# A change to a kernel

A Trainium2 kernel in raw Bass. Each change is traced through the code before it is run; then its result is given, and at the end why.

## The inputs

From the reference program:

~~~python
D_MODEL = 2048
BATCH = 1
SEQ = 256
DEPTH = 1
ALPHA = (2.0 * DEPTH) ** 0.25
BETA = (8.0 * DEPTH) ** -0.25
LN_EPS = 1e-5
RMS_EPS = 1e-5
SSD_D_INNER = 2 * D_MODEL
SSD_HEAD_DIM = 64
SSD_N_HEADS = SSD_D_INNER // SSD_HEAD_DIM
SSD_N_GROUPS = 8
SSD_HEADS_PER_GROUP = SSD_N_HEADS // SSD_N_GROUPS
SSD_D_STATE = 128
SSD_CONV_W = 4
SSD_CONV_DIM = SSD_D_INNER + 2 * SSD_N_GROUPS * SSD_D_STATE
SSD_CHUNK = 128
GLA_N_HEADS = 4
GLA_D_KEY = D_MODEL // 2
GLA_D_VALUE = D_MODEL
GLA_HEAD_K = GLA_D_KEY // GLA_N_HEADS
GLA_HEAD_V = GLA_D_VALUE // GLA_N_HEADS
GLA_GATE_RANK = 16
GLA_GATE_NORMALIZER = 16.0
GLA_CHUNK = 64
D_FF = 4 * D_MODEL
IN_SPLIT_SIZES = (SSD_D_INNER, SSD_CONV_DIM, SSD_N_HEADS, GLA_D_KEY, GLA_D_KEY, GLA_D_VALUE, GLA_D_VALUE, GLA_GATE_RANK, D_MODEL, D_MODEL)
D_IN_PROJ = SSD_D_INNER + SSD_CONV_DIM + SSD_N_HEADS + 2 * GLA_D_KEY + 2 * GLA_D_VALUE + GLA_GATE_RANK + 2 * D_MODEL
_first_inputs = first_inputs
DEPTH_2 = 2
GRID_W = 64
def setup_inputs(seed=0):
    out = dict(first_inputs(seed))
    for name, value in second_inputs(seed + 1).items():
        if name != "x":
            out[name + "_2"] = value
    return out
def setup_inputs(seed=0):
    import zlib
    import numpy as np
    out = dict(_drawn_inputs(seed))
    spreads = {}
    factors = {'norm_pre_2': 4.485,
     'norm_post_2': 6.879,
     'a_q_norm_2': 8.0,
     'a_k_norm_2': 8.0,
     'b_q_norm_2': 8.0,
     'b_kv_norm_2': 8.0,
     'c_rpb_2': 8.0}
    for name, (base, spread) in spreads.items():
        noise = np.random.default_rng([zlib.crc32(name.encode()), seed]).standard_normal(out[name].shape)
        drawn = base * np.exp(spread * noise) if base else spread * noise
        out[name] = __import__('jax').numpy.asarray(drawn.astype(out[name].dtype))
    for name, factor in factors.items():
        out[name] = (out[name] * factor).astype(out[name].dtype)
    return out
~~~

## The kernel

This version passes the check below. Parts that the changes do not touch are left out, as marked.

~~~python
from contextlib import ExitStack
import numpy as np
import concourse.bass as bass
import concourse.mybir as mybir
F32 = mybir.dt.float32
F32R = mybir.dt.float32r
ALU = mybir.AluOpType
ACT = mybir.ActivationFunctionType
AX = mybir.AxisListType.X
P = 128
S = 256
NT = S // P
D = 2048
KT = D // P
QK = 2
BLK = 512
NB = D // BLK
RAW_RING = 4
SPLIT_RING = 8
# ... lines 20 to 25 left out
SSD_IN = 2 * D
SSD_G, SSD_HG, SSD_P, SSD_N = 8, 8, 64, 128
SSD_H = SSD_G * SSD_HG
# ... lines 29 to 34 left out
GLA_H, GLA_K, GLA_V, GLA_C, GLA_R = 4, 256, 512, 64, 16
# ... lines 36 to 38 left out
COL_XBC = SSD_IN
COL_BC = COL_XBC + SSD_IN
COL_DT = COL_XBC + SSD_IN + 2 * SSD_G * SSD_N
COL_Q = COL_DT + SSD_H
COL_K = COL_Q + GLA_H * GLA_K
COL_V = COL_K + GLA_H * GLA_K
COL_G = COL_V + D
# ... lines 46 to 51 stand in the diff
B_QL, B_KVL, B_ROPE = 512, 256, 64
GRID = 64
ROWS = S // GRID
WIN_R, WIN_C = 8, 16
# ... lines 56 to 71 left out
DR = 2 * ROWS - 1
# ... lines 73 to 115 left out
        self.number, self.first, self.weight, self.x0, self.kts, self.n = number, first, weight, x0, kts, n
        self.kind, self.info, self.every = kind, info, every
        self.half = number % 2
        self.pieces = max(1, kts // QK)
        self.per = min(QK, kts)
        self.last = first + self.pieces - 1
        self.order, self.tiles = list(range(self.pieces)), None
        self.before, self.ends, self.flush = [], False, False
        self.halved, self.own, self.turns = {}, None, {}
    def tile(self, q, k):
        n = self.order[q] * QK + k
        return self.tiles[n] if self.tiles else self.x0 + n
# ... lines 128 to 151 left out
class Beside:
    def __init__(self, stages, sides):
        self.stages, self.coming, self.running = stages, list(sides), []
    def reach(self, p, every):
        while self.coming and self.coming[0][0] <= p:
            at, name, info = self.coming.pop(0)
            self.running.append([at, at, self.stages[name](*info)])
        for one in list(self.running):
            while one[1] <= p:
                after = next(one[2], "over")
                if after == "over":
                    self.running.remove(one)
                    break
                one[1] = p + every if after is None else one[0] + after
# ... lines 166 to 172 left out
def flat(ap):
    return ap.rearrange("p a b -> p (a b)")
# ... lines 175 to 185 left out
def tokens(t):
    return slice(t * P, (t + 1) * P)
# ... lines 188 to 191 left out
def weight_at(w, col, n):
    w = w.rearrange("(k p) n -> p k n", p=P)
    kts = min(QK, w.shape[1])
    return lambda q: [w[:, q * kts:(q + 1) * kts, col:col + n]]
def schedule(i):
    blocks, sides = [], []
    def block(weight, x0, kts, n, kind, *info, every=2):
        first = blocks[-1].last + 1 if blocks else 0
        blocks.append(Block(len(blocks), first, weight, x0, kts, n, kind, info, every))
        return blocks[-1]
    def beside(b, name, *info, at=None):
        sides.append((b.first + (b.every - 1 if at is None else at), name, info))
    def edge_of(n, last):
        left = HALVED
        for b in reversed(last):
            b.own = n
            for q in range(b.pieces - 1, -1, -1):
# ... lines 209 to 212 left out
        if n < 3:
            last[-1].turns[last[-1].pieces - 1, 1] = (n, 0)
    def edge_into(n, b):
        for q in range(2 * HALVED):
            b.halved[q] = ("begin", n, q // HALVED)
# ... lines 218 to 228 stand in the diff
    for g in range(SSD_G):
        into(COL_XBC + g * BLK)
        into(COL_Z + g * BLK)
# ... lines 232 to 238 stand in the diff
    at = SSD_FIRST + SSD_G * SSD_PACE
    sides.append((at, "gla_begin", ()))
    for h in range(GLA_H):
        sides.append((at + 6 + h * GLA_PACE, "gla", (h,)))
    beside(blocks[-1], "lower", at=0)
    upper = [KT + k if k < KT else k - KT for k in range(2 * KT)]
    for h in range(NB):
        b = block(weight_at(i["w_ssd_branch"][0], h * BLK, BLK), 0, 2 * KT, BLK, "ssd_branch", h, every=1)
        b.tiles = upper
    b.order = b.order[KT // QK:] + b.order[:KT // QK]
    beside(b, "heads_o", at=0)
    b.ends = True
    for j in range(NB):
        b = block(weight_at(i["w_gla_branch"][0], j * BLK, BLK), 0, KT, BLK, "gla_branch", j)
        if j == 0:
            beside(b, "sum_begins", 0)
# ... lines 255 to 275 left out
    for l in range(LAYERS):
# ... lines 277 to 298 left out
        for col in (C2_BG, C2_Q, C2_K, C2_V, C2_G):
# ... lines 300 to 304 left out
        first = A_H + B_H
# ... lines 306 to 318 left out
def emit(nc, ctx, values, i, out):
# ... lines 320 to 331 left out
    def scratch(name, shape):
        return nc.dram_tensor(name, shape, F32, kind="Internal").ap()
    raw = sb("raw", [P, RAW_RING, QK, BLK])
    w_hi = sb("w_hi", [P, SPLIT_RING, QK, BLK], F32R)
    w_lo = sb("w_lo", [P, SPLIT_RING, QK, BLK], F32R)
    x_hi = sb("x_hi", [P, 2 * KT, S], F32R)
    x_lo = sb("x_lo", [P, 2 * KT, S], F32R)
    drained = sb("stage", [P, 2, NT, BLK])
    arena = sb("arena", [P, 14080])
    ident = sb("ident", [P, P])
    columns = sb("columns", [P, LAYERS, KT])
    bank = [ctx.enter_context(nc.psum_tensor(f"bank{b}", [P, BLK], F32)) for b in range(8)]
    class Room:
        def __init__(self, at=0):
# ... lines 346 to 353 left out
            if len(shape) == 3:
                a = a.rearrange("p (a b c) -> p a b c", a=shape[0], b=shape[1])
            return a
# ... lines 357 to 363 stand in the diff
    proj, proj2 = rows(dram["proj"]), rows(dram["proj2"])
    gated = rows(scratch("gated", [S, D]))
    heads_y = turned_scratch("heads_y", SSD_G - SSD_UPPER)
    heads_o = turned_scratch("heads_o", GLA_H)
    hidden_by_feature = [turned_scratch(f"hidden{f}", NB - 1) for f in range(FF // D)]
    by_feature = {("proj", COL_BC + j * BLK): None for j in range(2 * SSD_G * SSD_N // BLK)}
    by_feature.update({("proj", COL_Q + j * BLK): None for j in range(2 * GLA_H * GLA_K // BLK)})
    by_feature.update({("proj2", col): None for col in (C2_Q, C2_K)})
    by_feature = {at: turned_scratch(f"{at[0]}_{at[1]}", 1)[0] for at in by_feature}
    skew = scratch("skew", [C_H * DR, GRID, P])
    decays = scratch("decays", [NT * SSD_H, P])
    blocks, sides = schedule(i)
    places = [(b, q) for b in blocks for q in range(b.pieces)]
    landed = [tally(f"raw{n}_landed", 16) for n in range(RAW_RING)]
    split_hi = tally("split_hi")
    split_lo = tally("split_lo")
    summed = tally("summed")
    drain_act = tally("drain_act")
    drain_dve = tally("drain_dve")
    stored = [tally(f"stored{n}", 16) for n in range(2)]
    branch_out = [tally(f"branch{n}_out", 16) for n in range(2)]
    load = [tally(f"load{n}", 16) for n in range(4)]
# ... lines 386 to 390 left out
    columns_in = tally("columns_in", 16)
# ... lines 392 to 394 left out
    ident_in = tally("ident_in", 16)
# ... lines 396 to 401 left out
    side_out = tally("side_out", 16)
# ... lines 403 to 405 left out
    shared = stage("shared", "pe act dve pool")
# ... lines 407 to 411 left out
    edge = stage("edge")
# ... lines 413 to 418 left out
    def sent_off(c):
        return (branch_out if c.kind == "ssd_branch" else stored)[c.half][c.number]
    def last_store(b, half):
        done = [c for c in blocks[:b.number + 1] if c.half == half and c.kind in ("dram", "shared_in", "ssd_branch")]
        return done[-1] if done else None
# ... lines 424 to 435 stand in the diff
    TAB = 10
    DT, AA, CS, EC, DW, DD = 0, 2, 4, 6, 8, 9
    tab = room(TAB, SSD_H)
    tri, ones = room(P), room(P)
    t_a, t_b, t_c = room(NT, SSD_H), room(NT, SSD_H), room(NT, SSD_H)
    alog, dt_bias = room(SSD_H), room(SSD_H)
# ... lines 442 to 459 left out
    lowt = room(S)
# ... lines 461 to 465 left out
    gk = room(NT, GLA_K)
# ... lines 467 to 490 left out
    junk = drained[:, :, :, :].rearrange("p a t n -> p (a t n)")
# ... lines 492 to 540 left out
    def tensor():
        pe = nc.tensor
        def turn(b, source, n=4):
            for k in range(n):
                op = pe.transpose(bank[b][:, k * P:(k + 1) * P], source[:, k * P:(k + 1) * P], ident[:, :])
            return op
        def zeros(n):
            for _ in range(n):
                pe.matmul(bank[7][:, 0:P], drained[:, 1, 0, 0:P], drained[:, 1, 0, 0:P], start=True, stop=True)
        def at_start():
            pe.wait_ge(*start.dve["zeros"])
# ... lines 552 to 580 stand in the diff
            n2 = NT * SSD_H
            pe.matmul(bank[4][:, 0:n2], tri, flat(tab[:, AA:AA + 2, :]), start=True, stop=True)
            pe.wait_ge(*shared.pool["ones"])
# ... lines 584 to 587 left out
            pe.transpose(bank[6][:, 0:P], flat(tab[:, CS:CS + 2, :]), ident[:, :]).then_inc(*shared.pe("cst"))
# ... lines 589 to 617 left out
        def gla_head(h):
            yield GLA_STEP["gk"]
            if h == 0:
                pe.wait_ge(*load[2]["low"])
# ... lines 622 to 628 left out
            op.then_inc(*gla.pe("gk", h))
            yield GLA_STEP["cs"]
            pe.wait_ge(*gla.dve["gk", h])
# ... lines 632 to 662 left out
        def nothing(*_):
            yield
# ... lines 665 to 670 left out
        def latents(l):
            for n, at in ((1, 4), (0, 10)):
                x, _, w, tiles = la.parts[n]
# ... lines 674 to 685 left out
        def attend(key, at, q_of, k_of, value, probs, pt, gate, rotated=None):
# ... lines 687 to 732 left out
        def grouped(l, u):
# ... lines 734 to 754 left out
        def neighbour(l):
            key = (l, "c", 0)
            yield from attend(key, UNIT_STEP["scores"], lambda h: nu.qt[:, h, :], lambda h: nu.kt[:, h, :],
# ... lines 758 to 764 stand in the diff
                j = b.info[0]
                for t in range(NT):
                    if j:
# ... lines 768 to 770 left out
            if b.kind == "hidden" and b.info[1] == NB - 1:
                f, j = b.info
                for t in range(NT):
                    pe.wait_ge(*(hidden.dve["lo", f - 1, j, t] if f else edge.dve["lo", 0, 4 + t]))
                    pe.wait_ge(*drain_dve[b.number])
                    turn(4 + t, hid[:, b.half, t, :]).then_inc(*hidden.pe("turned", f, j, t))
        def factor_ready(b, q, ts):
# ... lines 778 to 799 left out
            if b.kind == "gla_branch" and b.info[0] == 0 and q % 2 == 0:
                pe.wait_ge(*merge.dve["o_lo", 2 * k + 1])
            if b.kind == "dram" and b.info[0] == "latent" and b.info[1] in (0, 2 * BLK) and q == 0:
                pe.wait_ge(*unit.dve["latent_lo", b.info[2], 1 if b.info[1] else 0, 1])
        def stream():
            beside = Beside(stages, sides)
            for b, q, ts in in_turn(blocks):
                p = b.first + q
                r = p % SPLIT_RING
# ... lines 809 to 811 left out
                if q == 0 and ts[0] == 0:
                    for name, *info in b.before:
                        for _ in stages[name](*info):
# ... lines 815 to 824 stand in the diff
                for k in range(b.per):
                    xk = b.tile(q, k)
                    for t in ts:
                        if p < FINE:
                            pe.wait_ge(*(split_lo[p] if k else start.dve["w_lo", p]))
                        a, z_ = q == 0 and k == 0, q == b.pieces - 1 and k == b.per - 1
                        o = bank[2 * b.half + t][:, 0:b.n]
                        pe.matmul(o, x_hi[:, xk, tokens(t)], w_lo[:, r, k, 0:b.n], start=a, stop=False)
                        pe.matmul(o, x_hi[:, xk, tokens(t)], w_hi[:, r, k, 0:b.n], start=False, stop=False)
                        op = pe.matmul(o, x_lo[:, xk, tokens(t)], w_hi[:, r, k, 0:b.n], start=False, stop=z_)
                if ts[-1] == 0:
                    if q == b.pieces - 1:
                        op.then_inc(*tail(b.number))
                    continue
                op.then_inc(*summed(p))
                if p == 0:
                    zeros(FILL)
                if b.number and q == b.drain_at and not (blocks[b.number - 1].flush or blocks[b.number - 1].own is not None):
# ... lines 843 to 850 left out
    def scalar():
        act = nc.scalar
        A = act.activation
        def convert(p):
            b, q = places[p]
            act.wait_ge(*landed[p % RAW_RING][p])
            if p >= SPLIT_RING:
                act.wait_ge(*summed[p - SPLIT_RING])
            A(w_hi[:, p % SPLIT_RING, 0:b.per, 0:b.n], raw[:, p % RAW_RING, 0:b.per, 0:b.n], ACT.Copy).then_inc(
                *split_hi(p))
        def split_input(p):
            pair = slice(p * QK, (p + 1) * QK)
            act.wait_ge(*load[p % 4]["x", p])
            A(x_hi[:, pair, :], xin[:, pair, :], ACT.Copy).then_inc(*start.act("hi", p))
# ... lines 865 to 867 left out
        def all_stored(b):
            for s in both_landed(b):
                act.wait_ge(*s)
# ... lines 871 to 878 left out
        def at_start():
            for p in range(AHEAD):
                split_input(p)
                if p >= FINE:
                    convert(p)
                    continue
                act.wait_ge(*first_in[p][()])
                A(w_hi[:, p, 0, :], raw[:, p, 0, :], ACT.Copy).then_inc(*start.act("w_hi", p))
                act.wait_ge(*second_in[p][()])
                A(w_hi[:, p, 1, :], raw[:, p, 1, :], ACT.Copy).then_inc(*split_hi(p))
            act.dma_start(ident[:, :], i["identity"]).then_inc(*ident_in())
            yield
        def ssd_shared():
            yield 2
            act.wait_ge(*start.dve["lo", KT // QK - 1])
            act.dma_start(tri, i["causal"]).then_inc(*load[0]("tri"))
# ... lines 895 to 900 stand in the diff
            A(alog, alog, ACT.Exp).then_inc(*shared.act("a"))
            yield 14
            act.wait_ge(*shared.dve["cs"])
# ... lines 904 to 908 left out
            A(flat(t_b), bank[6][:, 0:P], ACT.Copy).then_inc(*shared.act("cst"))
            act.wait_ge(*shared.act.now)
            act.dma_start(decays, flat(t_b)).then_inc(*side_out("decays"))
        def ssd_group(g):
            if g == 0:
                all_stored(start_of["dram", "proj", COL_XBC])
                act.wait_ge(*side_out["decays"])
# ... lines 916 to 919 left out
            for c in range(CONV_T):
                block, at = divmod((c * SSD_G + g) * P, BLK)
# ... lines 922 to 924 left out
            act.dma_start(dec.rearrange("p t h n -> p t (h n)"),
                          bass.AP(decays.tensor, g * SSD_HG * P, [[0, P], [SSD_H * P, NT], [1, SSD_HG * P]])).then_inc(
# ... lines 927 to 939 left out
            for c in range(CONV_T):
                A(cv[:, c, :], ut[:, c, 0:S], ACT.Copy, scale=cw[:, c, 0:1]).then_inc(*ssd.act("first", g, c))
# ... lines 942 to 963 left out
            A(cross, bank[4][:, S:S + P], ACT.Copy).then_inc(*ssd.act("cross", g))
# ... lines 965 to 971 left out
            act.dma_start(z, proj[:, :, COL_Z + g * CH:COL_Z + (g + 1) * CH]).then_inc(*load[1]("ssd", g))
# ... lines 973 to 988 left out
            else:
                act.wait_ge(*ssd.dve["out", g])
                turned_store(act.dma_start, heads_y[g - SSD_UPPER], xt, lambda: side_out("heads_y", g))
        def turned_lower():
            def fetch(n):
                act.dma_start(halves[n % 2], turned_rows(heads_y[n])).then_inc(*half_in[n % 2](n))
            act.wait_ge(*side_out["heads_y", SSD_G - 1])
# ... lines 996 to 1002 stand in the diff
                for t in range(NT):
                    yield LOWER_FIRST + 3 * n + t
                    m = 2 * n + t
                    act.wait_ge(*turned.dve["turned", m])
                    if t == 0:
                        act.wait_ge(*summed[end - KT // QK + 2 * n + 1])
# ... lines 1009 to 1011 left out
                    fetch(n + 2)
        def gla_begin():
            act.wait_ge(*ssd.dve["out", SSD_G - 1])
# ... lines 1015 to 1022 stand in the diff
            act.dma_start(gkw[GLA_R:GLA_R + 1, :, :].rearrange("p h k -> p (h k)"), i["gla_gk_b"]).then_inc(
                *load[2]("low"))
            act.dma_start(gnw, row_of(i["gla_norm_w"][0], GLA_V)).then_inc(*load[2]("low"))
            yield
        def gla_head(h):
# ... lines 1028 to 1030 left out
            all_stored(start_of["dram", "proj", COL_G])
            for to, at, n in ((g_q, COL_Q, GLA_K), (g_k, COL_K, GLA_K)):
                block, c = divmod(h * n, BLK)
                act.dma_start(to, turned_rows(by_feature["proj", at + block * BLK])[:, c // P:(c + n) // P, :]).then_inc(
                    *load[3]("gla", h))
            act.dma_start(g_v, proj[:, :, COL_V + h * GLA_V:COL_V + (h + 1) * GLA_V]).then_inc(*load[0]("gla", h))
            yield GLA_STEP["gk"]
# ... lines 1038 to 1040 left out
            A(flat(gk), flat(e3), ACT.Ln).then_inc(*gla.act("ln", h))
            act.wait_ge(*gla.act.now)
            A(flat(e1), flat(gk), ACT.Exp, scale=-1.0).then_inc(*gla.act("inverse", h))
            yield GLA_STEP["qk"] + 1
            all_stored(start_of["dram", "proj", COL_G + h * BLK])
            act.dma_start(g_g, proj[:, :, COL_G + h * GLA_V:COL_G + (h + 1) * GLA_V]).then_inc(*load[1]("gla", h))
# ... lines 1047 to 1059 left out
            A(att[0:GLA_C, 0:NT, GLA_C:P], bank[4][0:GLA_C, 0:S].rearrange("p (t n) -> p t n", t=NT)[:, :, GLA_C:P],
              ACT.Copy).then_inc(*gla.act("inner", h))
            A(att[:, NT, :], bank[4][:, 2 * P:3 * P], ACT.Copy).then_inc(*gla.act("cross", h))
# ... lines 1063 to 1076 left out
        def turn_heads_o():
            act.wait_ge(*side_out["heads_o", GLA_H - 1])
# ... lines 1079 to 1083 left out
            for n in range(NB):
                for t in range(NT):
# ... lines 1086 to 1088 left out
                    act.wait_ge(*summed[begin + 2 * n + 1])
                    high(4 + k % 4, 4 * n, t).then_inc(*merge.act("o_hi", k))
        def gate_of(gate, grow, j, which):
            at = COL_GATE + which * D + j * BLK
            act.dma_start(gate, proj[:, :, at:at + BLK]).then_inc(*mix_in[which](j))
# ... lines 1094 to 1134 left out
        def edge_stage(n):
# ... lines 1136 to 1202 left out
        def make_skew(l):
# ... lines 1204 to 1211 left out
        def latents(l):
            act.dma_start(la.gq, row_of(i["b_q_norm_2"][l], B_QL)).then_inc(*load[0]("latents", l))
            act.dma_start(la.gkv, row_of(i["b_kv_norm_2"][l], B_KVL)).then_inc(*load[0]("latents", l))
            for n, at in ((1, 0), (0, 8)):
                x, _, w, tiles = la.parts[n]
# ... lines 1217 to 1231 left out
        def out_of_banks(key, to, banks, width):
            heads = to.shape[1]
            act.wait_ge(*unit.pe[key])
            for h in range(0, heads, 2):
                n = min(2, heads - h)
                A(to[0:width, h:h + n, :], bank[banks[h // 2]][0:width, 0:n * S].rearrange("p (h n) -> p h n", h=n),
                  ACT.Copy).then_inc(*unit.act(*((key[0] + "t",) if key[0] in "qk" else (key[0],)), *key[1:]))
        def attend(key, at, probs, pt, scale, of_bias, gate, gate_col, x0):
# ... lines 1240 to 1248 left out
            def take_probs(t):
                act.wait_ge(*unit.pe["turned_probs", *key, t])
                for n in range(2):
                    A(pt[:, 2 * n:2 * n + 2, :], bank[4 + n][:, :].rearrange("p (h n) -> p h n", h=2),
                      ACT.Copy).then_inc(*unit.act("pt", *key, t))
# ... lines 1254 to 1269 left out
        def fetch_gate(key, gate, col):
            all_stored(start_of["dram", "proj2", col // BLK * BLK if col < C2_CQ else col, key[0]])
            act.dma_start(gate, proj2[:, :, col:col + UW]).then_inc(*gate_in(*key))
        def grouped(l, u):
# ... lines 1274 to 1277 left out
            else:
                act.wait_ge(*unit.pe["latent", l, 0, NT - 1])
                act.wait_ge(*unit.dve["latent_lo", l, 0, NT - 1])
                act.wait_ge(*side_out["skew", l])
# ... lines 1282 to 1287 left out
            if u == 0:
                act.dma_start(ga.gq, row_of(i["a_q_norm_2"][l], HD)).then_inc(*load[0]("unit", *key))
                act.dma_start(ga.gk, row_of(i["a_k_norm_2"][l], HD)).then_inc(*load[0]("unit", *key))
# ... lines 1291 to 1318 left out
        def neighbour(l):
# ... lines 1320 to 1322 left out
            for to, at in ((nu.q, C2_Q), (nu.k, C2_K)):
                all_stored(start_of["dram", "proj2", at, l])
                act.dma_start(to, turned_rows(by_feature["proj2", at])).then_inc(*load[3]("unit", *key))
            all_stored(start_of["dram", "proj2", C2_V, l])
# ... lines 1327 to 1332 stand in the diff
        def hidden_turned(f, j):
            half = j % 2
            act.wait_ge(*hidden_out[half][f, j])
# ... lines 1336 to 1339 left out
            if j == 0:
                act.wait_ge(*summed[start_of["hidden", f, 0].first - 1])
            for t in range(NT):
                act.wait_ge(*hidden.dve["turned", f, j, t])
# ... lines 1344 to 1350 stand in the diff
                act.wait_ge(*edge.act["root", 1 + b.info[-1], "hs"])
                return {"scale": hs[:, 0, :]}
            return {}
        def result(b):
            before = store_before(b)
# ... lines 1356 to 1369 stand in the diff
                n, l = b.info
                act.wait_ge(*summed[b.last])
                x, _, w, _ = la.parts[n]
                if n:
                    A(kr[:, 0, :], bank[2 * b.half][:, w:b.n], ACT.Copy, **scaled(b))
                A(x[:, 0, :], bank[2 * b.half][:, 0:w], ACT.Copy, **scaled(b)).then_inc(*drain_act(b.number))
            if b.kind == "ssd_branch":
                h = b.info[0]
                sigmoid(s_gate, 0, h)
            if b.kind == "gla_branch":
                j = b.info[0]
                sigmoid(m_gate, 1, j)
                for t in range(NT):
                    act.wait_ge(*merge.pe["turned", j, t])
                    if j == 0 and t == 0:
                        act.wait_ge(*summed[start_of["gla_branch", 0].first - 1])
# ... lines 1386 to 1393 left out
        def squares_of(b):
            what, j, _ = b.info
            act.wait_ge(*drain_dve[b.number])
# ... lines 1397 to 1401 left out
        def store(b):
            if b.kind == "ssd_branch":
                h = b.info[0]
                act.wait_ge(*drain_dve[b.number])
                act.dma_start(gated[:, :, h * BLK:(h + 1) * BLK], drained[:, b.half, :, :]).then_inc(
# ... lines 1407 to 1409 left out
        def stream():
            beside = Beside(stages, sides)
            for b in blocks:
# ... lines 1413 to 1415 left out
                for q in range(b.pieces):
# ... lines 1417 to 1423 left out
                    if b.number and q == b.drain_at and not (blocks[b.number - 1].flush or blocks[b.number - 1].own is not None):
# ... lines 1425 to 1437 left out
    def vector():
        dve = nc.vector
        TT, STT, TS = dve.tensor_tensor, dve.scalar_tensor_tensor, dve.tensor_scalar
        def convert(p):
            b, q = places[p]
            dve.wait_ge(*split_hi[p])
            TT(w_lo[:, p % SPLIT_RING, 0:b.per, 0:b.n], raw[:, p % RAW_RING, 0:b.per, 0:b.n],
               w_hi[:, p % SPLIT_RING, 0:b.per, 0:b.n].bitcast(F32), ALU.subtract).then_inc(*split_lo(p))
        def split_input(p):
            pair = slice(p * QK, (p + 1) * QK)
            dve.wait_ge(*start.act["hi", p])
            TT(x_lo[:, pair, :], xin[:, pair, :], x_hi[:, pair, :].bitcast(F32), ALU.subtract).then_inc(
# ... lines 1450 to 1455 left out
        def root_of(st, key, to, sums, n, eps):
            TS(to, sums, 1.0 / n, eps, ALU.mult, ALU.add).then_inc(*st.dve("mean", *key))
            dve.wait_ge(*st.dve.now)
            dve.reciprocal(to, to).then_inc(*st.dve("recip", *key))
        def log1p_exp(st, key, to, x, e, u):
            STT(e, x, -1.0, x, ALU.mult, ALU.max).then_inc(*st.dve("abs", *key))
            dve.wait_ge(*st.act[("exp", *key)])
            TS(u, e, 1.0, None, ALU.add).then_inc(*st.dve("u", *key))
            dve.wait_ge(*st.dve.now)
            STT(e, u, -1.0, e, ALU.add, ALU.subtract).then_inc(*st.dve("e", *key))
# ... lines 1466 to 1473 left out
        def at_start():
            dve.memset(drained[:, 1, 0, 0:P], 0.0).then_inc(*start.dve("zeros"))
            for p in range(AHEAD):
                split_input(p)
                if p >= FINE:
                    convert(p)
                    continue
                dve.wait_ge(*start.act["w_hi", p])
                TT(w_lo[:, p, 0, :], raw[:, p, 0, :], w_hi[:, p, 0, :].bitcast(F32), ALU.subtract).then_inc(
                    *start.dve("w_lo", p))
                dve.wait_ge(*split_hi[p])
# ... lines 1485 to 1497 stand in the diff
            STT(dts, flat(t_a), 0.0, dts, ALU.max, ALU.add).then_inc(*shared.dve("dt"))
            dve.wait_ge(*shared.dve.now)
            dve.wait_ge(*shared.act["a"])
# ... lines 1501 to 1505 left out
            dve.tensor_copy(flat(tab[:, CS:CS + 2, :]), bank[4][:, 0:NT * SSD_H]).then_inc(*shared.dve("cs"))
            dve.wait_ge(*shared.dve.now)
            TT(alog, bank[5][:, 0:SSD_H], tab[:, CS, :], ALU.subtract).then_inc(*shared.dve("left"))
            dve.wait_ge(*shared.act["left"])
            TT(tab[:, DW, :], tab[:, DT, :], alog, ALU.mult).then_inc(*shared.dve("dw"))
        def ssd_group(g):
# ... lines 1512 to 1521 left out
            def conv(tiles):
                for c in tiles:
                    dve.wait_ge(*ssd.act["first", g, c])
                for w in range(1, CONV_W):
                    for c in tiles:
                        if w > 1:
                            dve.wait_ge(*ssd.dve["conv", g, w - 1, c])
                        STT(cv[:, c, :], ut[:, c, w:w + S], cw[:, c, w:w + 1], cv[:, c, :], ALU.mult,
                            ALU.add).then_inc(*ssd.dve("conv", g, w, c))
            def tap(w):
# ... lines 1532 to 1534 left out
                if w:
# ... lines 1536 to 1538 left out
                    TT(xt, xt, u, ALU.add).then_inc(*ssd.dve("tap", g, w))
                    return
                if g > SSD_UPPER:
                    dve.wait_ge(*side_out["heads_y", g - 1])
# ... lines 1543 to 1546 left out
                TT(xt, xt, wide(tap_b.unsqueeze(1), [P, NT, CH]), ALU.add).then_inc(*ssd.dve("tap", g, 0))
# ... lines 1548 to 1744 left out
        def edge_stage(n):
# ... lines 1746 to 1786 left out
            def low(m):
# ... lines 1788 to 1879 left out
        def make_skew(l):
# ... lines 1881 to 1884 left out
        def latents(l):
# ... lines 1886 to 1901 left out
        def rope(x, heads, n, cos, sin, tmp, done, to=None, into=lambda a: a):
# ... lines 1903 to 1975 left out
        def grouped(l, u):
# ... lines 1977 to 2016 left out
        def neighbour(l):
# ... lines 2018 to 2024 left out
            for t in range(NT):
                bt = nu.bias[:, t, :].rearrange("p (h n) -> p h n", h=C_H)
                TT(bt, bt, wide(nu.mask[:, t, :].unsqueeze(1), [P, C_H, S]), ALU.add).then_inc(
# ... lines 2028 to 2037 left out
        def hidden_turned(f, j):
# ... lines 2039 to 2041 left out
            for t in range(NT):
# ... lines 2043 to 2046 left out
                turn(by_tile(bank[6 + t]), hid_in[half][:, :, tokens(t)]).then_inc(*hidden.dve("turned", f, j, t))
            yield 3
            for t in range(NT):
                dve.wait_ge(*hidden.act["hi", f, j, t])
                lower(6 + t, KT + 4 * j, t).then_inc(*hidden.dve("lo", f, j, t))
        def nothing(*_):
# ... lines 2053 to 2059 stand in the diff
                dve.wait_ge(*edge.act["root", 1 + b.info[-1], "hs"])
                return TS(to, sums, hs[:, 1, :], None, ALU.mult)
            return dve.tensor_copy(to, sums)
        def result(b):
# ... lines 2064 to 2073 stand in the diff
            if b.kind == "latent_in":
                n, l = b.info
                x, _, w, _ = la.parts[n]
                if n:
                    out_of_bank(b, kr[:, 1, :], bank[2 * b.half + 1][:, w:b.n])
                dve.wait_ge(*drain_act[b.number])
                out_of_bank(b, x[:, 1, :], bank[2 * b.half + 1][:, 0:w]).then_inc(*drain_dve(b.number))
            if b.kind == "ssd_branch":
                h = b.info[0]
                sigmoid(s_gate, s_grow, 0, h)
                if before:
                    dve.wait_ge(*sent_off(before))
                dve.wait_ge(*merge.act["gate", 0, h, NT - 1])
                for t in range(NT):
                    op = TT(drained[:, b.half, t, :], bank[2 * b.half + t][:, :], s_gate[:, t, :], ALU.mult)
                op.then_inc(*drain_dve(b.number))
            if b.kind == "gla_branch":
# ... lines 2091 to 2097 left out
                op.then_inc(*drain_dve(b.number))
                dve.wait_ge(*drain_dve.now)
                dve.wait_ge(*other_in[j])
                for t in range(NT):
                    TT(merged[:, b.half, t, :], merged[:, b.half, t, :], other[:, t, :], ALU.add).then_inc(
# ... lines 2103 to 2106 left out
            if b.kind == "hidden":
# ... lines 2108 to 2117 left out
                op.then_inc(*drain_dve(b.number))
# ... lines 2119 to 2121 left out
            if b.kind == "sum":
                what, j, add = b.info
# ... lines 2124 to 2129 left out
                if what[0] == "rest" and j == 0:
                    dve.wait_ge(*drain_dve.now)
                if what[0] == "down" and what[1]:
                    dve.wait_ge(*drain_dve.now)
# ... lines 2134 to 2137 left out
                op.then_inc(*drain_dve(b.number))
                if what in (("mix",), ("down", FF // D - 1)):
                    dve.wait_ge(*drain_dve.now)
# ... lines 2141 to 2145 left out
        def stream():
            beside = Beside(stages, sides)
            for b in blocks:
# ... lines 2149 to 2151 left out
                for q in range(b.pieces):
# ... lines 2153 to 2157 left out
                    if b.number and q == b.drain_at and not (blocks[b.number - 1].flush or blocks[b.number - 1].own is not None):
                        result(blocks[b.number - 1])
                    beside.reach(p, b.every)
                if b.ends:
                    beside.finish()
# ... lines 2163 to 2165 left out
    def gpsimd():
        pool = nc.gpsimd
        for l in range(LAYERS):
            pool.dma_start(drained[l * KT:(l + 1) * KT, 1, 1, 0:P],
                           i["norm_pre_2"][l].rearrange("(k p) -> k p", p=P)).then_inc(*columns_in(l))
        pool.wait_ge(*start.dve["zeros"])
        for r in range(CONV_W - 1):
            pool.dma_start(before_proj[r, COL_XBC:COL_XBC + SSD_IN].rearrange("(a n) -> a n", n=P),
                           drained[0:SSD_IN // P, 1, 0, 0:P]).then_inc(*zeros_out(r))
        pool.wait_ge(*start.dve["lo", KT // QK - 1])
        pool.memset(ones, 1.0).then_inc(*shared.pool("ones"))
# ... lines 2177 to 2186 stand in the diff
                    continue
                to = rows(dram[b.info[0]])[:, :, b.info[1]:b.info[1] + b.n]
                pool.dma_start(to, drained[:, b.half, :, 0:b.n]).then_inc(*stored[b.half](b.number))
        def biases(l):
            pool.wait_ge(*unit.pe["turned_out", l, "b", 0, NT - 1])
            pool.wait_ge(*unit.dve["out_lo", l, "b", 0, NT - 1])
            pool.wait_ge(*side_out["skew", l])
            pool.dma_start(nu.mask, rows(i["window"])).then_inc(*bias_in(l))
            for r in range(ROWS):
                half = slice((r % 2) * GRID, (r % 2 + 1) * GRID)
                for hh in range(C_H):
                    pool.dma_start(nu.bias[half, r // 2, hh * S:(hh + 1) * S].rearrange("p (a b) -> p a b", a=ROWS),
                                   bass.AP(skew.tensor, (hh * DR + ROWS - 1 - r) * GRID * P + GRID - 1,
                                           [[P - 1, GRID], [GRID * P, ROWS], [1, GRID]])).then_inc(*bias_in(l))
        def residual(l):
# ... lines 2202 to 2204 left out
            first = start_of["sum", ("rest", l), 0, True].first
            for at, j, weights in RESIDUAL[l]:
                pool.wait_ge(*summed[first + at])
# ... lines 2208 to 2214 left out
        for b in blocks:
            if b.kind == "hidden" and b.info[1] < NB - 1:
                f, j = b.info
                pool.wait_ge(*drain_dve[b.number])
# ... lines 2219 to 2226 left out
    def sync():
        sp = nc.sync
        for p, (b, q) in enumerate(places):
            slot = p % RAW_RING
            if p >= RAW_RING:
                sp.wait_ge(*split_lo[p - RAW_RING])
# ... lines 2233 to 2235 left out
            col = 0
            for part in b.weight(b.order[q]):
# ... lines 2238 to 2242 left out
                sp.dma_start(raw[:, slot, 0:b.per, col:col + width], part).then_inc(*landed[slot](p))
                col += width
        for m in RESULT:
            c, t = CHUNKS[m]
            cols = slice(c * BLK, (c + 1) * BLK)
            sp.wait_ge(*edge.dve["y", 1 + LAYERS, m])
# ... lines 2249 to 2256 left out
def constants():
# ... lines 2258 to 2263 left out
        half = n // 2
# ... lines 2265 to 2272 left out
    col = tok % GRID
    first = np.clip(col - WIN_C // 2, 0, GRID - WIN_C)[:, None]
# ... lines 2275 to 2306 left out
~~~

## The check

Each version is built for the chip and then run in the instruction-level simulator with its race detector on. The run must end, and the outputs must be finite and agree with the reference within bounds. A version can fail by a data race, a semaphore race, a deadlock, NaN or inf, wrong values, a read of memory that it has not written, or a refusal by the build. The simulator fills memory that was never written with NaN and refuses most reads of bytes that still belong to an earlier tile.

## Change 1, to the kernel above

~~~diff
--- before.py
+++ after.py
@@ -46,6 +46,8 @@
 COL_GK = COL_G + D
 COL_GATE = COL_GK + GLA_R
 N_IN = COL_GATE + 2 * D
+SMALL = SSD_H + GLA_R
+EARLY = (BLK - SMALL) // 2
 LAYERS = 2
 HD = 128
 A_H, A_KV, B_H, C_H = 8, 2, 4, 4
@@ -218,11 +220,12 @@
         for m, at in enumerate(((0, 0), (2, 0), (3, 0), (1, 1), (3, 1), (5, 0), (4, 1))):
             b.turns[at] = (n, m + 1)
     w_in = i["w_in"][0]
-    def into(col, every=1):
-        return block(weight_at(w_in, col, BLK), 0, KT, BLK, "dram", "proj", col, every=every)
-    w_dt, w_gk = weight_at(w_in, COL_DT, SSD_H), weight_at(w_in, COL_GK, GLA_R)
+    def into(col, every=1, n=BLK):
+        return block(weight_at(w_in, col, n), 0, KT, n, "dram", "proj", col, every=every)
+    w_dt, w_gk = weight_at(w_in, COL_DT, SSD_H), weight_at(w_in, COL_GK, GLA_R + EARLY)
     into(COL_BC).before = [("start",)]
-    block(lambda q: w_dt(q) + w_gk(q), 0, KT, SSD_H + GLA_R, "shared_in")
+    block(lambda q: w_dt(q) + w_gk(q), 0, KT, SMALL + EARLY, "shared_in", "proj", COL_GATE, every=1)
+    beside(blocks[-1], "columns", at=0)
     beside(into(COL_BC + BLK), "shared", at=0)
     for j in range(2, 2 * SSD_G * SSD_N // BLK):
         into(COL_BC + j * BLK)
@@ -232,7 +235,8 @@
         into(COL_Q + g * BLK)
     for j in range((COL_GK - COL_G) // BLK):
         into(COL_G + j * BLK)
-    for j in range(2 * NB):
+    into(COL_GATE + EARLY, n=BLK - EARLY)
+    for j in range(1, 2 * NB):
         into(COL_GATE + j * BLK)
     for g in range(SSD_G):
         sides.append((SSD_FIRST + g * SSD_PACE, "ssd", (g,)))
@@ -357,7 +361,7 @@
     before_proj = scratch("proj", [CONV_W - 1 + S, N_IN])
     dram = {
         "proj": before_proj[CONV_W - 1:, :],
-        "shared": scratch("shared", [SSD_H + GLA_R, S]),
+        "shared": scratch("shared", [GLA_R, S]),
         "proj2": scratch("proj2", [S, N_IN2]),
         "latent": scratch("latent", [S, 2048]),
     }
@@ -424,12 +428,11 @@
     def store_before(b):
         return last_store(blocks[b.number - 1], b.half) if b.number else None
     def drained_by(b):
-        if b.kind == "shared_in":
-            return drain_act[b.number]
         return drain_dve[b.number] if b.own is None else edge.dve["sum", b.own, b.info[1], NT - 1]
     start_of = {}
     for b in blocks:
         start_of.setdefault((b.kind, *b.info), b)
+    shared_block = start_of["shared_in", "proj", COL_GATE]
     room = Room()
     xin = room(KT, S)
     room = Room()
@@ -552,29 +555,19 @@
             zeros(WARM)
             pe.wait_ge(*start.dve["lo", 0])
             yield
-        def shared_columns(b, q):
-            p = b.first + q
-            r = p % SPLIT_RING
-            pe.wait_ge(*split_lo[p])
-            o = bank[2 * b.half][0:b.n, 0:S]
-            for k in range(b.per):
-                xk = b.tile(q, k)
-                a, z_ = q == 0 and k == 0, q == b.pieces - 1 and k == b.per - 1
-                pe.matmul(o, w_lo[:, r, k, 0:b.n], x_hi[:, xk, :], start=a, stop=False)
-                pe.matmul(o, w_hi[:, r, k, 0:b.n], x_hi[:, xk, :], start=False, stop=False)
-                op = pe.matmul(o, w_hi[:, r, k, 0:b.n], x_lo[:, xk, :], start=False, stop=z_)
-            op.then_inc(*summed(p))
+        def norm_columns():
+            pe.wait_ge(*ident_in[()])
+            pe.wait_ge(*columns_in[LAYERS - 1])
+            n = LAYERS * KT
+            pe.transpose(bank[6][:, P:P + n], drained[0:n, 1, 1, 0:P], ident[0:n, 0:n]).then_inc(*shared.pe("columns"))
+            yield
         def ssd_shared():
             yield 5
-            pe.wait_ge(*ident_in[()])
-            pe.wait_ge(*drain_act[start_of["shared_in",].number])
-            for t in range(NT):
-                op = pe.transpose(bank[6][:, t * SSD_H:(t + 1) * SSD_H], drained[0:SSD_H, 1, 0, tokens(t)],
-                                  ident[0:SSD_H, 0:SSD_H])
-            pe.wait_ge(*columns_in[LAYERS - 1])
-            n = LAYERS * KT
-            op = pe.transpose(bank[6][:, P:P + n], drained[0:n, 1, 1, 0:P], ident[0:n, 0:n])
-            op.then_inc(*shared.pe("dt"))
+            pe.wait_ge(*drain_dve[shared_block.number])
+            pe.wait_ge(*shared.dve["columns"])
+            for t in range(NT):
+                op = pe.transpose(bank[6][0:GLA_R, tokens(t)], drained[:, 1, t, SSD_H:SMALL], ident[:, :])
+            op.then_inc(*shared.pe("gk"))
             yield 13
             pe.wait_ge(*shared.dve["aa"])
             pe.wait_ge(*load[0]["shared"])
@@ -758,7 +751,7 @@
                               lambda h, kt: nu.v[:, kt, h * HD:(h + 1) * HD], nu.probs, nu.pt, nu.gate)
         stages = {"start": at_start, "shared": ssd_shared, "ssd": ssd_group, "lower": nothing,
                   "gla_begin": nothing, "gla": gla_head, "heads_o": nothing, "sum_begins": nothing, "norm_weights": nothing,
-                  "edge": nothing, "skew": nothing, "latents": latents, "grouped": grouped,
+                  "edge": nothing, "skew": nothing, "latents": latents, "grouped": grouped, "columns": norm_columns,
                   "latent_unit": latent_unit, "neighbour": neighbour, "post_begins": nothing, "hidden": nothing}
         def result(b):
             if b.kind == "gla_branch":
@@ -815,10 +808,6 @@
                             pass
                     if b.number >= 2:
                         pe.wait_ge(*drained_by(blocks[b.number - 2]))
-                if b.kind == "shared_in":
-                    shared_columns(b, q)
-                    beside.reach(p, b.every)
-                    continue
                 factor_ready(b, q, ts)
                 if ts[0] == 0 and p >= FINE:
                     pe.wait_ge(*split_lo[p])
@@ -895,6 +884,13 @@
             act.dma_start(dt_bias, row_of(i["ssd_dt_bias"][0], SSD_H)).then_inc(*load[0]("dt_bias"))
             act.dma_start(alog, row_of(i["ssd_A_log"][0], SSD_H)).then_inc(*load[0]("alog"))
             act.dma_start(tab[:, DD, :], row_of(i["ssd_D"][0], SSD_H)).then_inc(*load[0]("shared"))
+            yield 6
+            act.wait_ge(*shared.pe["gk"])
+            A(drained[0:GLA_R, 1, :, SMALL + EARLY:SMALL + EARLY + P],
+              bank[6][0:GLA_R, 0:S].rearrange("p (t n) -> p t n", t=NT), ACT.Copy).then_inc(*shared.act("gk"))
+            act.wait_ge(*shared.act.now)
+            act.dma_start(dram["shared"].rearrange("p (t n) -> p t n", t=NT),
+                          drained[0:GLA_R, 1, :, SMALL + EARLY:SMALL + EARLY + P]).then_inc(*load[1]("low"))
             yield 9
             log1p_exp(shared, (), flat(tab[:, DT:DT + 2, :]), flat(t_b), flat(t_c))
             act.wait_ge(*load[0]["shared"])
@@ -996,7 +992,7 @@
             act.wait_ge(*ssd.pe["off", SSD_G - 1])
             fetch(0)
             fetch(1)
-            all_stored(start_of["dram", "proj", COL_GATE])
+            all_stored(start_of["dram", "proj", COL_GATE + EARLY])
             gate_of(s_gate, s_grow, 0, 0)
             end = start_of["ssd_branch", 0].first
             for n in range(4):
@@ -1015,8 +1011,8 @@
             act.wait_ge(*ssd.pe["off", SSD_G - 1])
             act.wait_ge(*side_out["heads_y", SSD_G - 1])
             act.wait_ge(*turned.dve["ones"])
-            act.wait_ge(*stored[1][start_of["shared_in",].number])
-            act.dma_start(lowt[0:GLA_R, :], dram["shared"][SSD_H:SSD_H + GLA_R, :]).then_inc(*load[2]("low"))
+            act.wait_ge(*load[1]["low"])
+            act.dma_start(lowt[0:GLA_R, :], dram["shared"]).then_inc(*load[2]("low"))
             for to, name in ((tri64, "causal64"), (most, "most64"), (least, "least64")):
                 act.dma_start(to, i[name]).then_inc(*load[2]("low"))
             act.dma_start(gkw[0:GLA_R, :, :].rearrange("p h k -> p (h k)"), i["gla_gk_w"][0]).then_inc(*load[2]("low"))
@@ -1327,6 +1323,8 @@
             act.dma_start(nu.v, proj2[:, :, C2_V:C2_V + UW]).then_inc(*load[0]("unit", *key))
             yield from attend(key, UNIT_STEP["scores"], nu.probs, nu.pt, HD ** -0.5, True, nu.gate, C2_G,
                               KT + A_H + B_H)
+        def nothing(*_):
+            yield
         def post_begins(l):
             all_stored(start_of["sum", ("rest", l), 0, True])
             yield
@@ -1344,7 +1342,7 @@
                 high(6 + t, KT + 4 * j, t).then_inc(*hidden.act("hi", f, j, t))
         stages = {"start": at_start, "shared": ssd_shared, "ssd": ssd_group, "lower": turned_lower,
                   "gla_begin": gla_begin, "gla": gla_head, "heads_o": turn_heads_o, "sum_begins": sum_begins, "norm_weights": norm_weights,
-                  "edge": edge_stage, "skew": make_skew, "latents": latents, "grouped": grouped,
+                  "edge": edge_stage, "skew": make_skew, "latents": latents, "grouped": grouped, "columns": nothing,
                   "latent_unit": latent_unit, "neighbour": neighbour, "post_begins": post_begins, "hidden": hidden_turned}
         def scaled(b):
             if b.kind == "latent_in" or b.info[0] == "proj2":
@@ -1356,14 +1354,14 @@
             if b.kind == "shared_in":
                 act.wait_ge(*summed[b.last])
                 act.wait_ge(*zeros_out[CONV_W - 2])
-                A(drained[0:b.n, b.half, 0, 0:S], bank[2 * b.half][0:b.n, 0:S], ACT.Copy).then_inc(
-                    *drain_act(b.number))
+                A(drained[:, b.half, 0, 0:b.n], bank[2 * b.half][:, 0:b.n], ACT.Copy).then_inc(*drain_act(b.number))
             if b.kind == "dram":
                 act.wait_ge(*summed[b.last])
                 if before:
                     act.wait_ge(*sent_off(before))
                     if before.kind == "shared_in":
-                        act.wait_ge(*shared.pe["dt"])
+                        act.wait_ge(*load[1]["low"])
+                        act.wait_ge(*shared.dve["t_a", NT - 1])
                 A(drained[:, b.half, 0, 0:b.n], bank[2 * b.half][:, 0:b.n], ACT.Copy, **scaled(b)).then_inc(
                     *drain_act(b.number))
             if b.kind == "latent_in":
@@ -1485,13 +1483,16 @@
                 TT(w_lo[:, p, 1, :], raw[:, p, 1, :], w_hi[:, p, 1, :].bitcast(F32), ALU.subtract).then_inc(
                     *split_lo(p))
             yield
+        def norm_columns():
+            yield 2
+            dve.wait_ge(*shared.pe["columns"])
+            dve.tensor_copy(flat(columns[:, :, :]), bank[6][:, P:P + LAYERS * KT]).then_inc(*shared.dve("columns"))
         def ssd_shared():
             yield 9
             dve.wait_ge(*load[0]["shared"])
-            dve.wait_ge(*shared.pe["dt"])
-            for t in range(NT):
-                TT(t_a[:, t, :], bank[6][:, t * SSD_H:(t + 1) * SSD_H], dt_bias, ALU.add).then_inc(*shared.dve("t_a", t))
-            dve.tensor_copy(flat(columns[:, :, :]), bank[6][:, P:P + LAYERS * KT]).then_inc(*shared.dve("columns"))
+            dve.wait_ge(*drain_dve[shared_block.number])
+            for t in range(NT):
+                TT(t_a[:, t, :], drained[:, 1, t, 0:SSD_H], dt_bias, ALU.add).then_inc(*shared.dve("t_a", t))
             dve.wait_ge(*shared.dve.now)
             dts = flat(tab[:, DT:DT + 2, :])
             log1p_exp(shared, (), dts, flat(t_a), flat(t_b), flat(t_c))
@@ -2053,7 +2054,7 @@
             yield
         stages = {"start": at_start, "shared": ssd_shared, "ssd": ssd_group, "lower": turned_lower,
                   "gla_begin": gla_begin, "gla": gla_head, "heads_o": turn_heads_o, "sum_begins": nothing, "norm_weights": nothing,
-                  "edge": edge_stage, "skew": make_skew, "latents": latents, "grouped": grouped,
+                  "edge": edge_stage, "skew": make_skew, "latents": latents, "grouped": grouped, "columns": norm_columns,
                   "latent_unit": latent_unit, "neighbour": neighbour, "post_begins": nothing, "hidden": hidden_turned}
         def out_of_bank(b, to, sums):
             if b.kind == "latent_in" or b.info[0] == "proj2":
@@ -2064,10 +2065,14 @@
             before = store_before(b)
             dve.wait_ge(*summed[b.last])
             if b.kind == "shared_in":
-                return
+                dve.wait_ge(*drain_act[b.number])
+                dve.tensor_copy(drained[:, b.half, 1, 0:b.n], bank[2 * b.half + 1][:, 0:b.n]).then_inc(
+                    *drain_dve(b.number))
             if b.kind == "dram":
                 if before:
                     dve.wait_ge(*sent_off(before))
+                    if before.kind == "shared_in":
+                        dve.wait_ge(*load[1]["low"])
                 dve.wait_ge(*drain_act[b.number])
                 out_of_bank(b, drained[:, b.half, 1, 0:b.n], bank[2 * b.half + 1][:, 0:b.n]).then_inc(
                     *drain_dve(b.number))
@@ -2177,10 +2182,11 @@
         def sends(some):
             for b in some:
                 pool.wait_ge(*drain_act[b.number])
+                pool.wait_ge(*drain_dve[b.number])
                 if b.kind == "shared_in":
-                    pool.dma_start(dram["shared"], drained[0:b.n, b.half, 0, 0:S]).then_inc(*stored[b.half](b.number))
+                    pool.dma_start(proj[:, :, COL_GATE:COL_GATE + EARLY], drained[:, b.half, :, SMALL:b.n]).then_inc(
+                        *stored[b.half](b.number))
                     continue
-                pool.wait_ge(*drain_dve[b.number])
                 if b.info[:2] in by_feature:
                     turned_store(pool.dma_start, by_feature[b.info[:2]], drained[:, b.half, :, :],
                                  lambda: stored[b.half](b.number))
~~~

### Trace

1. Hunks in order.
 - Constants: `SMALL` = 64+16 = 80, `EARLY` = (512-80)//2 = 216.
 - Schedule: `into` takes `n`; the small block is 296 wide, with info ("proj", COL_GATE), `every=1` and a new side stage "columns".
 - Gate blocks: the first begins at COL_GATE+216 and is 296 wide; j then runs from 1.
 - DRAM "shared" shrinks to [16, 256].
 - `drained_by` is `drain_dve` for the shared block too; `shared_block` is a new name.
 - PE: `shared_columns` goes; `norm_columns` (bank 6, columns 128:160) and the gk transposes (bank 6, 0:256) come.
 - PE table entry and stream: the shared block joins the ordinary loop.
 - ACT: copies gk to `drained[0:16,1,:,296:424]` and stores it on `load[1]`; key change in `turned_lower`; `gla_begin` waits `load[1]["low"]`; `nothing` and the table entry added; drains changed.
 - DVE: `norm_columns`, dt read from `drained`, table entry, a drain of t=1, an extra wait.
 - Pool: waits both drains and stores 216 gate columns.

2. Does the column map hold? `w_dt(q) + w_gk(q)` loads widths 64 and 16+216 = 232, total 296 = `SMALL + EARLY`. Since COL_GATE = COL_GK+16, the second part ends at COL_GATE+216. In `drained`, dt is 0:64, gk 64:80, gate 80:296. Pool stores 80:296 to COL_GATE:COL_GATE+216, and the later block covers +216 to +512. No gap and no overlap. Each matmul output has 296 fp32, within one bank.

3. Block numbers: BC0 is 0 (p 0-7), shared is 1 (p 8-15, half 1, banks 2 and 3), BC1 is 2 (16-23), BC2 is 3 (24-31, half 1), BC3 is 4 (32-39). PE's ordinary loop uses `x_hi` as stationary and gives [128 tokens, 296] in `bank[2]` and `bank[3]`. That is the layout both drains read. Block 3 reuses the banks after `drained_by(blocks[1])`, now `drain_dve[1]`; DVE waits `drain_act[b.number]` before its copy, so both readers are covered. `factor_ready` is now called for block 1, and most of its body is left out.

4. Can "columns" hang? It starts at p=8. PE waits `ident_in[()]` and `columns_in[LAYERS - 1]`. ACT issues the identity load at the end of `at_start`, which needs only input and the first pieces; Pool issues the column loads before any wait. DVE yields 2, so at p=10 it waits `shared.pe["columns"]`, which PE gives after p=8. PE's p=8 needs `split_lo[8]`, not DVE's p=10 stage. The exact AHEAD is left out, but at DVE position 10 the conversions that PE p=8 needs are already issued. The generator's end gives "over" and is removed. ACT's `nothing` yields once. No cycle.

5. Who last touched the bytes that the new drains overwrite? ACT writes `drained[:,1,0,0:296]` after `summed[b.last]` = `summed[15]` and `zeros_out[CONV_W - 2]`. PE's `zeros` reads precede summed[15] on PE, where the Trainium skill's tensor engine page says matmuls complete in program order; the Pool DMA reads end at zeros_out. DVE writes `drained[:,1,1,0:296]`, where the norm columns sit in partitions 0:32, columns 0:128. Their only reader is the PE transpose, awaited by DVE at p=10, while result(1) is issued in block 2, p≥16. The wider drain does not overtake the column read.

6. PE at p=16+5=21: `wait_ge(*drain_dve[shared_block.number])`. Can DVE get there? result(1) sits at block 2's `drain_at`, whose value is left out; the former code waited at this same step for ACT's result at the same `drain_at`. DVE needs only `summed[15]` and `drain_act[1]` beyond its conversions, and those lean on PE positions no later than its own. With `drain_at` at 5 or less nothing waits for PE beyond 21. The move from ACT to DVE then adds only one forward hop.

7. Bank 6. The columns transpose fills 128:160; DVE copies it and increments `shared.dve("columns")`; PE waits that before writing `bank[6][0:GLA_R, tokens(t)]`, 0:128 and 128:256. Transpose operands: input [128,16], identity [128,128], output [16,128]; legal. ACT waits `shared.pe["gk"]` at p=22 and copies [16,2,128]. Could PE's later "cst" transpose into `bank[6][:, 0:P]` meet that copy? PE waits `shared.dve["aa"]`; on DVE that follows `log1p_exp`, which waits `shared.act[("exp",...)]`; ACT issues exp at step 9, after `act.wait_ge(*shared.act.now)` on the gk copy. Ordered, so no bank collision.

8. The ACT write `drained[0:16,1,:,296:424]`: no earlier accessor, and disjoint from Pool's 80:296, PE's 64:80 and DVE's 0:64. Its DMA is issued after `shared.act.now`, so the source is complete. Destination `dram["shared"]` viewed [16,2,128] matches, and its only printed reader, `gla_begin`, waits `load[1]["low"]`.

9. Block 3 reuses half 1 of `drained`; its `store_before` is block 1. ACT waits `sent_off(before)` = `stored[1][1]` (Pool's read), `load[1]["low"]` (the gk DMA, which implies PE's and ACT's uses), and `shared.dve["t_a", NT - 1]` (DVE's dt read). DVE waits stored, low and `drain_act[3]`; the last carries its own t_a completion. These results are issued at p≥32; gk is at 22 and t_a at 25. The removed `shared.pe["dt"]` wait is thereby replaced for every reader.

10. Is `load[1]` a semaphore race? Earlier uses are ("x",1) and ("x",5), both awaited by ACT in `split_input` before the low DMA is issued. Next is `load[1]("ssd", g)` inside `ssd_group`, which starts with `all_stored` of the COL_XBC block, a block after BC3. By then ACT has already passed the low wait in block 3's result. So the low DMA is alone in flight on it, and the mixed counts that the Trainium skill's DMA page warns of cannot arise at its waits. The late wait in `gla_begin` asks for a count already seen.

11. dt on DVE: t=0 was written by ACT, and DVE's own drain waited for that; t=1 is its own, awaited by `drain_dve[1]`. dt_bias is awaited through `load[0]["shared"]`. Both operands start at partition 0. `shared.dve.now` then covers t_a. ACT's exp at p=25 pairs with DVE at p=25 as before; ACT at p=22 blocks only on PE p=21, which is closed in step 6.

12. Gate reads: `all_stored(start_of["dram", "proj", COL_GATE + EARLY])` waits for stores on both halves through its helper (body left out). The stored[1] count for any later half-1 block includes block 1's 16, so the early 216 columns have landed too. The key exists, and other gate columns keep their keys for j≥1. Pool waits both drains before block 1's store. `start_of["shared_in", "proj", COL_GATE]` matches the new info, and ("proj", COL_GATE) is not in `by_feature`.

13. Weighing: no fault stands. The riskiest access is the reuse of `drained[:,1,...]` by block 3 while dt, gk and the early gate are still being read. It closes on `act.wait_ge(*load[1]["low"])` with `act.wait_ge(*shared.dve["t_a", NT - 1])` and the stored wait. What remains is in left-out lines: `drain_at`, `factor_ready` and the helper of `all_stored`. The forecast is that the version passes.

Verdict before the run: it passes the check (chance of passing: 86 in 100).

### Result

The version passed the check. It also gave the right result on a Trainium2 chip.

## Why change 1 passed

A near version failed with a semaphore race:

~~~text
SemaphoreRace: Activation (I-16546) waits for semaphore $150 side_out >= 16, which can be met by Activation (I-16486) (incremented it to 16) and also by Activation (I-16533) (incremented it to 32): on hardware the wait may pass after either.
~~~

From that version to this one:

~~~diff
--- before.py
+++ after.py
@@ -891,5 +891,5 @@
             act.wait_ge(*shared.act.now)
             act.dma_start(dram["shared"].rearrange("p (t n) -> p t n", t=NT),
-                          drained[0:GLA_R, 1, :, SMALL + EARLY:SMALL + EARLY + P]).then_inc(*side_out("low"))
+                          drained[0:GLA_R, 1, :, SMALL + EARLY:SMALL + EARLY + P]).then_inc(*load[1]("low"))
             yield 9
             log1p_exp(shared, (), flat(tab[:, DT:DT + 2, :]), flat(t_b), flat(t_c))
@@ -1012,5 +1012,5 @@
             act.wait_ge(*side_out["heads_y", SSD_G - 1])
             act.wait_ge(*turned.dve["ones"])
-            act.wait_ge(*side_out["low"])
+            act.wait_ge(*load[1]["low"])
             act.dma_start(lowt[0:GLA_R, :], dram["shared"]).then_inc(*load[2]("low"))
             for to, name in ((tri64, "causal64"), (most, "most64"), (least, "least64")):
@@ -1361,5 +1361,5 @@
                     act.wait_ge(*sent_off(before))
                     if before.kind == "shared_in":
-                        act.wait_ge(*side_out["low"])
+                        act.wait_ge(*load[1]["low"])
                         act.wait_ge(*shared.dve["t_a", NT - 1])
                 A(drained[:, b.half, 0, 0:b.n], bank[2 * b.half][:, 0:b.n], ACT.Copy, **scaled(b)).then_inc(
@@ -2073,5 +2073,5 @@
                     dve.wait_ge(*sent_off(before))
                     if before.kind == "shared_in":
-                        dve.wait_ge(*side_out["low"])
+                        dve.wait_ge(*load[1]["low"])
                 dve.wait_ge(*drain_act[b.number])
                 out_of_bank(b, drained[:, b.half, 1, 0:b.n], bank[2 * b.half + 1][:, 0:b.n]).then_inc(
~~~

The easiest place to break is the completion semaphore of the new gk store, `dram["shared"]`. In the near version it counted on `side_out`, which the `decays` store also uses: `act.dma_start(decays, flat(t_b)).then_inc(*side_out("decays"))`. ACT issues the gk store at piece 22 and `decays` at about piece 30. No ACT wait on the gk store lies between them. The wait in block 3's drain comes only at piece 32 or later.

The message fits: I-16486 brings `side_out` to 16, I-16533 to 32, and I-16546 waits for 16. Likely these are the gk store, the decays store and that drain wait. The message gives the rule: either increment can meet the wait. The Trainium skill's DMA page gives the chip reason: two DMAs in flight on one semaphore mix their partial counts.

With `load[1]("low")` the printed neighbours are ordered. The input loads are awaited before it. `load[1]("ssd", g)` follows `all_stored(start_of["dram", "proj", COL_XBC])`, which comes after block 3's drain on ACT. On DVE too, since Pool's XBC store waits `drain_dve`, later than DVE's own `load[1]["low"]` wait. The `gla_begin` wait repeats a count that ACT has already seen.

The trace in hindsight. The forecast was right. Step 10 decided it: it asked whether `load[1]` has two DMAs in flight and closed that on the ACT wait in block 3's drain, before the ssd load. It argued only from ACT's order, which is enough, since the ssd load then comes after the increments that both waits count; DVE's matching wait is ordered too, through `drain_dve` and Pool's XBC store. Piece numbers 21, 22, 25 and 32 recount correctly, as do the widths 80, 216 and 296. Step 4 leaned on the unprinted AHEAD, step 6 on `drain_at`, step 8's "no earlier accessor" on left-out lines, and step 12 on the helper of `all_stored`. The pass settles those doubts for the simulator, and the chip run gave the right result.

To carry over. When a change adds a DMA store whose completion is awaited late, list every other DMA on the same semaphore and check that the next one's increment is ordered either after each wait on the store or after the increments which that wait counts.
